# A change to a kernel

A Trainium2 kernel in raw Bass. Each change is traced through the code before it is run; then its result is given, and at the end why.

## The inputs

From the reference program:

~~~python
D_MODEL = 1024
BATCH = 1
SEQ = 1024
DEPTH = 1
GRID_W = 64
CTX_LEN = 256
D_MIX = D_MODEL
D_ATTN = D_MIX // 2
D_POOL = D_MIX - D_ATTN
MLA_HEADS = 4
QK_NOPE_DIM = 128
QK_ROPE_DIM = 64
QK_HEAD_DIM = QK_NOPE_DIM + QK_ROPE_DIM
V_HEAD_DIM = D_ATTN // MLA_HEADS
Q_LORA_RANK = 256
KV_LORA_RANK = 128
ROPE_AXIS_DIM = QK_ROPE_DIM // 2
ROPE_BASE = 10000.0
POOL_WINDOWS = (2, 4, 8, 16)
POOL_GROUPS = len(POOL_WINDOWS)
POOL_GROUP_DIM = D_POOL // POOL_GROUPS
Q_BLOCK = 128
NORM_EPS = 1e-6
OFF_CQ = 0
OFF_CKV = OFF_CQ + Q_LORA_RANK
OFF_KR = OFF_CKV + KV_LORA_RANK
OFF_GA = OFF_KR + QK_ROPE_DIM
OFF_PIN = OFF_GA + D_ATTN
OFF_GP = OFF_PIN + D_POOL
D_IN_PROJ = OFF_GP + D_POOL
DEPTH_2 = 2
N_EVEN = (DEPTH_2 + 1) // 2
N_ODD = DEPTH_2 // 2
CHUNK = 64
EPS = 1e-6
RET_HEADS = 4
RET_DV = D_MODEL // 2 // RET_HEADS
RET_DK = RET_DV
GLA_HEADS = 4
GLA_DV = D_MODEL // 2 // GLA_HEADS
GLA_DK = GLA_DV // 2
GLA_RANK = 16
GLA_TAU = 16.0
AB_IN = sum(AB_SIZES)
HGRN_DK = 128
def setup_inputs(seed=0):
    out = dict(first_inputs(seed))
    for name, value in second_inputs(seed + 1).items():
        if name != "x":
            out[name + "_2"] = value
    return out
def setup_inputs(seed=0):
    import zlib
    import numpy as np
    out = dict(_drawn_inputs(seed))
    spreads = {}
    factors = {'ctx': 6.634,
     'c_ctx': 3.5,
     'b_mod': 3.04,
     'q_lora_g': 8.0,
     'kv_lora_g': 6.098,
     'q_norm_g': 8.0,
     'k_norm_g': 8.0,
     'pool_scale': 2.733,
     'norm_mix_g_2': 2.807,
     'norm_ffn_g_2': 7.829,
     'final_norm_g_2': 8.098,
     'gla_b_a2_2': 3.723,
     'ret_norm_g_2': 21.721,
     'gla_norm_g_2': 8.0,
     'hgrn_lb_logits_2': 7.348,
     'hgrn_norm_g_2': 24.822}
    for name, (base, spread) in spreads.items():
        noise = np.random.default_rng([zlib.crc32(name.encode()), seed]).standard_normal(out[name].shape)
        drawn = base * np.exp(spread * noise) if base else spread * noise
        out[name] = __import__('jax').numpy.asarray(drawn.astype(out[name].dtype))
    for name, factor in factors.items():
        out[name] = (out[name] * factor).astype(out[name].dtype)
    return out
~~~

## The kernel

This version passes the check below. Parts that the changes do not touch are left out, as marked.

~~~python
import math
from contextlib import ExitStack, contextmanager
import numpy as np
import concourse.bass as bass
from concourse import mybir
P = 128
F32 = mybir.dt.float32
I32 = mybir.dt.int32
U32 = mybir.dt.uint32
ALU = mybir.AluOpType
ACT = mybir.ActivationFunctionType
AX = mybir.AxisListType
ds = bass.ds
D = 1024
T = 1024
CTX = 256
NT = T // P
NC_T = CTX // P
KD = D // P
HEADS = 4
NOPE, ROPE = 128, 64
QK = NOPE + ROPE
LORA_Q, LORA_KV = 256, 128
LR = LORA_Q + LORA_KV + ROPE
KEYS = T + CTX
NK = KEYS // P
# ... lines 27 to 29 left out
NE = 8
# ... lines 31 to 44 left out
def shape_constants():
# ... lines 46 to 48 left out
    n = ROPE // 4
# ... lines 50 to 54 left out
    out["axial"] = np.stack([np.cos(ang), np.sin(ang) * sign]).astype(f)
# ... lines 56 to 75 left out
class Arena:
    def __init__(self, tensor):
        self.t = tensor
    def at(self, off, *shape):
        n = math.prod(shape)
        ap = self.t[:, off:off + n]
        if len(shape) == 2:
            return ap.rearrange("p (a b) -> p a b", a=shape[0])
        if len(shape) == 3:
            return ap.rearrange("p (a b c) -> p a b c", a=shape[0], b=shape[1])
        return ap
def cols(v):
    return v.rearrange("(k p) -> p k", p=P)
def rows(v, n=P):
    return v.rearrange("(a n) -> a n", a=1).broadcast_to([n, v.shape[0]])
def credit(eng, sem, n):
    eng.nop().then_inc(sem, n)
def norm_stage(nc, g, name, src, n, eps_d, dst, scale, shift=None, rows_out=None):
    ss, sq, rs = g.small.at(0, 16), g.small.at(16, 16), g.small.at(32, 16)
    junk, xs = g.scratch.at(0, D), g.scratch.at(D, 2, D)
    with stage(nc, name, "squares", "root", "rstd", "xs", "tr", "ev", "sh", "r0", "r1") as (block, squares, root, rstd, xs_ready, tr_done, ev_done, shifted, r0, r1):
# ... lines 97 to 109 left out
        def _(act):
            with act.Fori(0, n) as t:
                nc.scalar.activation(junk, src[:, ds(t, 1), :].rearrange("p a d -> p (a d)"), ACT.Square, accum_out=ss[:, ds(t, 1)]).then_inc(squares, 1)
                act.drain()
            nc.scalar.activation(sq[:, 0:n], ss[:, 0:n], ACT.Sqrt, scale=1.0 / D, bias=g.eps[:, 0:1]).then_inc(root, 1)
        @block.vector
        def _(dve):
            dve.wait_ge(root, 1)
            nc.vector.reciprocal(rs[:, 0:n], sq[:, 0:n]).then_inc(rstd, 1)
            with dve.Fori(0, n // 2) as i:
                for b in range(2):
                    dve.wait_ge(tr_done, i * 2 + (b + 3))
                    nc.vector.tensor_tensor(dst[:, :, ds((i * 2 + b) * P, P)],
                                            g.ps[:, 2 * b:2 * b + 2, :].rearrange("p a (k t) -> p (a k) t", t=P),
                                            scale.unsqueeze(2).broadcast_to([P, KD, P]), ALU.mult).then_inc(ev_done, 1)
                    if shift is not None:
                        dve.drain()
                        nc.vector.tensor_tensor(dst[:, :, ds((i * 2 + b) * P, P)], dst[:, :, ds((i * 2 + b) * P, P)],
                                                shift.unsqueeze(2).broadcast_to([P, KD, P]), ALU.add).then_inc(shifted, 1)
        @block.gpsimd
        def _(pool):
            credit(pool, tr_done, 2)
            pool.wait_ge(rstd, 1)
            with pool.Fori(0, n // 2) as i:
                for b in range(2):
# ... lines 135 to 137 left out
                    nc.gpsimd.tensor_tensor(xs[:, b, :], src[:, ds(i * 2 + b, 1), :].rearrange("p a d -> p (a d)"),
                                            rs[:, ds(i * 2 + b, 1)].broadcast_to([P, D]), ALU.mult).then_inc(xs_ready, 1)
# ... lines 140 to 225 left out
def front_stage(nc, g, I):
    A = g.arena
# ... lines 228 to 232 left out
    wm, wmg = [A.at(16448 + 2048 * k, 2048) for k in range(KD)], [A.at(16448 + 1024 * k, 1024) for k in range(KD)]
    ctx, x = A.at(32832, NC_T, D), A.at(39872, NT, D)
    stacked, cs, others = A.at(34880, P), A.at(35008, KD, 32), A.at(35264, P)
    xs = [A.at(8192 + 1024 * b, D) for b in range(2)]
    junk_l = A.at(15872, LORA_Q + LORA_KV)
# ... lines 238 to 250 stand in the diff
    vectors = [I["b_mod"].rearrange("a d -> (a d)"), I["norm_g"].rearrange("a d -> (a d)"),
               I["q_lora_g"].rearrange("a d -> (a d)"), I["kv_lora_g"].rearrange("a d -> (a d)"),
               I["norm_mix_g_2"].rearrange("a d -> (a d)"), I["norm_ffn_g_2"].rearrange("a d -> (a d)"),
               I["hgrn_lb_logits_2"].rearrange("a d -> (a d)"), I["gla_b_a2_2"].rearrange("a d -> (a d)"),
               I["q_norm_g"].rearrange("a d -> (a d)")[0:NOPE], I["k_norm_g"].rearrange("a d -> (a d)")[0:NOPE]]
    F_ORDER = (3, 2, 1, 0)
    FILL = 2 * NT
    def tile_of(t):
        return x[:, t, :] if t < NT else ctx[:, t - NT, :]
    def norm_of(t):
        return ht_x[:, :, t * P:(t + 1) * P] if t < NT else ht_c[:, :, (t - NT) * P:(t - NT + 1) * P]
    def fills(i):
        before = [min(FILL, n + n // 2) for n in (i, i + 1)]
        return range(before[0], before[1] if i < NK else FILL)
# ... lines 265 to 276 stand in the diff
                src = I["x"].rearrange("a t d -> (a t) d")[t * P:(t + 1) * P, :] if t < NT else I["ctx"].rearrange("a t d -> (a t) d")[(t - NT) * P:(t - NT + 1) * P, :]
                sp.dma_start(tile_of(t), src).then_inc(x_in[t], 16)
            sp.dma_start(g.ident, I["ident"]).then_inc(cvec, 16)
            sp.dma_start(stacked[0:8, :], I["c"].rearrange("a (k p) -> (a k) p", p=P)).then_inc(cvec, 16)
            sp.dma_start(stacked[8:16, :], I["c_ctx"].rearrange("(k p) -> k p", p=P)).then_inc(cvec, 16)
            for k in range(KD):
                sp.dma_start(wm[k], w_mod[k][:, 0:2048]).then_inc(m_in[k], 16)
# ... lines 284 to 287 left out
            for t in range(2, NK):
# ... lines 289 to 292 left out
            for i in range(2):
                sp.dma_start(g.axial[:, i, :, :], I["axial"][i].rearrange("(t p) r -> p t r", p=P)).then_inc(axial, 16)
            sp.dma_start(g.tri, I["before"]).then_inc(axial, 16)
            sp.wait_ge(xs_made, 6)
            sp.dma_start(wq, I["w_uq"].rearrange("a (k p) n -> p (a k) n", p=P)).then_inc(w_q, 16)
            sp.dma_start(wkv, I["w_ukv"].rearrange("a p n -> p (a n)")).then_inc(w_q, 16)
            sp.dma_start(rope_g[0], rows(I["q_norm_g"].rearrange("a n -> (a n)")[NOPE:QK])).then_inc(w_q, 16)
            sp.dma_start(rope_g[1], rows(I["k_norm_g"].rearrange("a n -> (a n)")[NOPE:QK])).then_inc(w_q, 16)
            sp.wait_ge(x_tr, NK)
# ... lines 302 to 319 stand in the diff
            for n, f in enumerate(F_ORDER):
                if n:
                    sp.wait_ge(pooled, n)
                sp.dma_start(inv, rows(I["inv_count"][f])).then_inc(inv_in, 16)
            sp.wait_ge(br_in, 32)
        @block.tensor
        def _(pe):
# ... lines 327 to 341 left out
            def turn_latents(t):
                pe.wait_ge(lat_made, t + 1)
                if t:
                    pe.wait_ge(lat_taken, t)
                for k in range(3):
                    last = nc.tensor.transpose(g.ps[:, 3, k * P:(k + 1) * P], lr[:, t, k * P:(k + 1) * P], g.ident)
# ... lines 348 to 356 stand in the diff
                            nc.tensor.matmul(g.ps[:, 4 + h, 0:384], lat[:, k, :], wq[:, k, h * 384:(h + 1) * 384], start=(k == 0), stop=(k == 1))
                for h in range(2):
                    last = nc.tensor.matmul(g.ps[:, 6 + h, :], lat[:, 2, :], wkv[:, h * 512:(h + 1) * 512], start=True, stop=True)
# ... lines 360 to 365 stand in the diff
                    for h in range(2):
                        last = nc.tensor.transpose(g.ps[:, 5 + 2 * a, h * P:(h + 1) * P], rop[a].rearrange("p h r -> p (h r)")[:, h * P:(h + 1) * P], g.ident)
                last.then_inc(h_tr, 1)
            def filler(j):
                t, half = j % NT, j // NT
                if t == 0:
                    pe.wait_ge(w_gp if half else w_ga, 16)
                if j < 2:
                    pe.wait_ge(g_row, 1)
                else:
                    pe.wait_ge(fill_taken, j - 1)
                for k in range(KD):
                    last = nc.tensor.matmul(g.ps[:, j % 2, :], ht_x[:, k, t * P:(t + 1) * P], (w1 if half else w0)[:, k, :], start=(k == 0), stop=(k == KD - 1))
                last.then_inc(fill, 1)
# ... lines 380 to 382 left out
            for k in range(KD):
                pe.wait_ge(m_in[k], 16)
# ... lines 385 to 399 left out
            for t in range(NK):
                if t == NK - 1:
                    turn_latents(0)
                low_rank(t)
                if t + 2 < NK:
# ... lines 405 to 418 left out
                    for h in range(2):
                        last = nc.tensor.matmul(g.ps[:, h, :], g.ones, gate_cols[:, 4 * h:4 * h + 4, :].rearrange("p k n -> p (k n)"), start=True, stop=True)
                    last.then_inc(gate_done, 1)
            pe.wait_ge(w_q, 64)
# ... lines 423 to 435 stand in the diff
                f = F_ORDER[n]
                pe.wait_ge(pooled, n + 1)
                if n == 0:
                    pe.wait_ge(w_p_made, 1)
                    pe.wait_ge(lat_taken, NK)
                else:
                    pe.wait_ge(y_taken, n)
                for t in range(NT):
                    last = nc.tensor.matmul(g.ps[:, 2 + t // 4, (t % 4) * P:(t % 4 + 1) * P], pt[:, f, PAD // 2 + t * P:PAD // 2 + (t + 1) * P], wp[:, f, :], start=True, stop=True)
                last.then_inc(y_done, 1)
            pe.wait_ge(w_pin, 16)
            for n, f in enumerate(F_ORDER):
                for h in range(2):
                    i = 2 * n + h
                    if i < 2:
                        pe.wait_ge(fill_taken, FILL)
                    else:
                        pe.wait_ge(pin_taken, i - 1)
                    for k in range(KD):
                        last = nc.tensor.matmul(g.ps[:, h, :], w0[:, k, f * P:(f + 1) * P], ht_x[:, k, h * 512:(h + 1) * 512], start=(k == 0), stop=(k == KD - 1))
                    last.then_inc(pin, 1)
# ... lines 457 to 460 left out
        def _(dve):
            V = nc.vector
            V.memset(cs, 0.0).then_inc(first, 1)
            V.memset(g.zeros, 0.0)
            V.memset(g.eps[:, 0:1], EPS)
# ... lines 466 to 472 left out
            def scaled(t):
                dve.wait_ge(root, t + 1)
                V.reciprocal(rs[:, t:t + 1], sq[:, t:t + 1])
                dve.drain()
                V.tensor_scalar(xs[t % 2], tile_of(t), rs[:, t:t + 1], None, ALU.mult).then_inc(xs_made, 1)
            def modulated(t):
                b, j = 2 + 2 * (t % 2), int(t >= NT)
                dve.wait_ge(x_tr, t + 1)
                V.tensor_tensor(norm_of(t), g.ps[:, b:b + 2, :].rearrange("p a (k t) -> p (a k) t", t=P), g.a1[:, j, :].unsqueeze(2).broadcast_to([P, KD, P]), ALU.mult)
                dve.drain()
                V.tensor_tensor(norm_of(t), norm_of(t), g.b1[:, j, :].unsqueeze(2).broadcast_to([P, KD, P]), ALU.add).then_inc(ht_made, 1)
# ... lines 484 to 488 left out
            V.tensor_tensor(g.mod[:, 0:16, :].rearrange("p (j m) i -> p j m i", m=4), g.ps[:, 1, :].rearrange("p (m j q) -> p j m q", m=4, j=4)[:, :, :, 0:2],
                            g.b_mod[:, 0:16].rearrange("p (j m) -> p j m", m=4).unsqueeze(3).broadcast_to([P, 4, 4, 2]), ALU.add)
# ... lines 491 to 495 left out
            for t in range(NK):
                modulated(t)
                if t + 2 < NK:
# ... lines 499 to 502 left out
                if t == 5:
# ... lines 504 to 507 left out
                    V.tensor_tensor(gate_cols, g.ident.unsqueeze(1).broadcast_to([P, KD, P]), g.mod[:, 16:24, 0].unsqueeze(2).broadcast_to([P, KD, P]), ALU.mult).then_inc(g_cols, 1)
# ... lines 509 to 511 left out
            def latents(t):
                dve.wait_ge(lr_made, t + 1)
                V.reciprocal(lrs[:, t, :], lsq[:, t, :])
                dve.drain()
                V.tensor_scalar(lr[:, t, 0:LORA_Q], lr[:, t, 0:LORA_Q], lrs[:, t, 0:1], None, ALU.mult)
                V.tensor_scalar(lr[:, t, LORA_Q:LORA_Q + LORA_KV], lr[:, t, LORA_Q:LORA_Q + LORA_KV], lrs[:, t, 1:2], None, ALU.mult).then_inc(lat_made, 1)
            def take_latents(t):
                dve.wait_ge(lat_tr, t + 1)
# ... lines 520 to 550 stand in the diff
                if t < NT:
                    V.tensor_copy(g.qr.rearrange("p h (q s) -> p s h q", s=NT)[:, t, :, :], g.ps[:, 5, 0:2 * P].rearrange("p (h t) -> p h t", h=2))
                V.tensor_copy(g.kr[:, :, t * P:(t + 1) * P], g.ps[:, 7, 0:2 * P].rearrange("p (h t) -> p h t", h=2)).then_inc(rope_taken, 1)
            latents(0)
            take_latents(0)
# ... lines 556 to 577 stand in the diff
                if n == 0:
                    dve.wait_ge(br_in, 32)
                to = g.br[:, :, 512 + f * P:512 + (f + 1) * P]
                V.tensor_tensor(to, to, g.ps[:, 2:4, :].rearrange("p a (t n) -> p (a t) n", n=P), ALU.mult).then_inc(y_taken, 1)
            for i, f in enumerate(F_ORDER):
                u, width = pt[:, f, :], WINDOWS[f]
                dve.wait_ge(pin_taken, 2 * (i + 1))
# ... lines 585 to 596 left out
                V.tensor_tensor(u[:, PAD // 2:PAD // 2 + T], mean, u[:, PAD // 2:PAD // 2 + T], ALU.subtract).then_inc(pooled, 1)
# ... lines 598 to 601 left out
        def _(act):
# ... lines 603 to 609 left out
            act.wait_ge(first, 1)
            nc.scalar.activation(cs[:, :, 0:2].rearrange("p k j -> p j k"), g.vec[:, 0:16].rearrange("p (j k) -> p j k", j=2), ACT.Silu).then_inc(cs_made, 1)
            act.wait_ge(was_set, 1)
            def square(t):
                act.wait_ge(x_in[t], 16)
                if t >= 2:
                    act.wait_ge(x_tr, t - 1)
                nc.scalar.activation(xs[t % 2], tile_of(t), ACT.Square, accum_out=ss[:, t:t + 1])
                act.drain()
                nc.scalar.activation(sq[:, t:t + 1], ss[:, t:t + 1], ACT.Sqrt, scale=1.0 / D, bias=g.eps[:, 0:1]).then_inc(root, 1)
            def take_low_rank(t):
# ... lines 621 to 623 left out
                nc.scalar.activation(junk_l[:, 0:LORA_Q], bank[:, 0:LORA_Q], ACT.Square, scale=LORA_Q ** -0.5, accum_out=lss[:, t, 0:1])
                nc.scalar.activation(junk_l[:, LORA_Q:LORA_Q + LORA_KV], bank[:, LORA_Q:LORA_Q + LORA_KV], ACT.Square, scale=LORA_KV ** -0.5, accum_out=lss[:, t, 1:2])
                act.drain()
                nc.scalar.activation(lsq[:, t, :], lss[:, t, :], ACT.Sqrt, bias=g.eps[:, 0:1]).then_inc(lr_made, 1)
            square(0)
            square(1)
            square(2)
            for t in range(NK):
                take_low_rank(t)
# ... lines 633 to 641 stand in the diff
                nc.scalar.activation(vals[1][:, :, 0:NOPE], kv[:, :, 0:NOPE], ACT.Copy)
                nc.scalar.activation(vals[1][:, :, NOPE:QK], lr[:, t, LORA_Q + LORA_KV:LR].unsqueeze(1).broadcast_to([P, HEADS, ROPE]), ACT.Copy)
                nc.scalar.activation(g.v[:, t, :].rearrange("p (h n) -> p h n", h=HEADS), kv[:, :, NOPE:NOPE + P], ACT.Copy).then_inc(qk_taken, 1)
                act.drain()
                for a in ((0, 1) if t < NT else (1,)):
                    for h in range(HEADS):
                        nc.scalar.activation(junk_h[:, h, :], vals[a][:, h, :], ACT.Square, accum_out=hss[:, a, h:h + 1])
                    act.drain()
                first_of = 0 if t < NT else 1
                nc.scalar.activation(hsq[:, first_of:2, :], hss[:, first_of:2, :], ACT.Sqrt, scale=1.0 / QK, bias=g.eps[:, 0:1]).then_inc(h_root, 1)
            def take_nope(t):
                act.wait_ge(h_tr, t + 1)
                if t < NT:
                    nc.scalar.activation(g.qt.rearrange("p h (q s) -> p s h q", s=NT)[:, t, :, :], g.ps[:, 4, :].rearrange("p (h t) -> p h t", h=HEADS), ACT.Copy, scale=g.head_g[:, 0:1])
# ... lines 656 to 671 stand in the diff
                for h in range(2):
                    act.wait_ge(pin, 2 * i + h + 1)
                    nc.scalar.activation(pt[:, f, PAD // 2 + h * 512:PAD // 2 + (h + 1) * 512], g.ps[:, h, :], ACT.Copy).then_inc(pin_taken, 1)
def attention_stage(nc, g, x, w_out):
    scale = QK ** -0.5
    units = [(h, t) for h in range(HEADS) for t in range(NT)]
    N = len(units)
    pieces = [(0, 4), (4, 8), (8, 10)]
    mx, nm, sm, ri = (g.small.at(4 * i, 2) for i in range(4))
    with stage(nc, "attn", "sc", "max", "neg", "exp", "tr", "ev", "pv", "rec", "o", "x") as (block, sc, maxed, neg, exped, tr_done, ev_done, pv, rec, o_done, x_in):
        @block.sync
        def _(sp):
            for b in range(2):
                sp.dma_start(g.w[b], w_out(b)).then_inc(g.early[b], 16)
            sp.dma_start(g.x, x).then_inc(x_in, 16)
            sp.wait_ge(x_in, 16)
            sp.dma_start(g.y_dram.rearrange("(p a) (b c) -> p (a b) c", p=P, c=ZERO_W), g.zeros.unsqueeze(1).broadcast_to([P, SLOTS // P * D // ZERO_W, ZERO_W])).then_inc(g.y_cleared, 16)
        @block.tensor
        def _(pe):
# ... lines 691 to 708 left out
            def values(u, i):
# ... lines 710 to 714 left out
                for k in range(a, b):
                    last = nc.tensor.matmul(g.ps[:, 7, 0:P], g.ptb[:, k * P:(k + 1) * P], g.v[:, k, h * P:(h + 1) * P], start=(k == 0), stop=(k == NK - 1))
# ... lines 717 to 729 left out
        def _(dve):
            def head(u):
# ... lines 732 to 737 left out
                nc.vector.tensor_scalar(nm[:, b:b + 1], mx[:, b:b + 1], -scale, None, ALU.mult).then_inc(neg, 1)
            head(0)
            for u in range(N):
# ... lines 741 to 749 left out
                nc.vector.reciprocal(ri[:, b:b + 1], sm[:, b:b + 1])
# ... lines 751 to 755 left out
        def _(act):
            for u in range(N):
# ... lines 758 to 761 left out
                nc.scalar.activation(g.p[:, b, :], g.ps[:, 3 * b:3 * b + 3, :].rearrange("p a n -> p (a n)")[:, 0:KEYS], ACT.Exp,
                                     bias=nm[:, b:b + 1], scale=scale, accum_out=sm[:, b:b + 1]).then_inc(exped, 1)
# ... lines 764 to 839 left out
def swiglu_up_stage(nc, g, name, xt, w_gate, w_up, out, n_f, tmp):
# ... lines 841 to 843 left out
    with stage(nc, name, "w0", "w1", "mm", "sg", "hv") as (block, w0, w1, mm, silu, hidden):
# ... lines 845 to 871 left out
        def _(act):
            with act.Fori(0, n_f // 2) as i:
                for j in range(4):
                    act.wait_ge(mm, i * 4 + (j + 1))
                    act.wait_ge(hidden, i * 4 + (j + 1))
                    nc.scalar.activation(tmp[:, j, :], g.ps[:, 2 * j, :], ACT.Silu).then_inc(silu, 1)
# ... lines 878 to 884 left out
def mixer_zero_stage(nc, g, I):
    A = g.arena
    w = I["ab_w_in_2"].rearrange("a k n -> (a k) n")
    w_ab = I["ab_w_out_2"].rearrange("a k n -> (a k) n")
    F, H, L, HALF = 2, HEADS, NLEV - 1, P // 2
    S = L + 2
# ... lines 891 to 904 left out
    m1, m2 = A.at(48640, 512), A.at(41216, 512)
# ... lines 906 to 910 left out
    tables_of = g.axial.rearrange("p a t r -> p (a t r)")
# ... lines 912 to 917 left out
    eg = [g.small.at(2 * b, F) for b in range(2)]
    ss, sq, rs = g.small.at(8, 8), g.small.at(16, 8), g.small.at(24, 8)
    ss1, sq1, rs1 = g.small.at(32, 1), g.small.at(33, 1), g.small.at(34, 1)
    qdec, kdec, norm_r, norm_g, posc = g.small.at(40, H), g.small.at(44, H), g.small.at(48, 1), g.small.at(49, 1), g.small.at(56, NT)
# ... lines 922 to 941 left out
    BA, BQK, DECAY, ROT, BVAL = 8, 10, 18, 22, 38
    names = ("consts", "pos_in", "w0", "w1", "wg0", "wg1", "wo0", "wo1", "mm", "v_taken", "ba_taken", "b_taken", "zed", "ln_made", "la_made",
             "floated", "pos_tr", "angles", "tables", "rot_taken", "rotated", "turned", "tr_taken",
# ... lines 945 to 948 left out
    with stage(nc, "m0", *names) as (block, consts, pos_in, w0, w1, wg0, wg1, wo0, wo1, mm, v_taken, ba_taken, b_taken, zed, ln_made, la_made,
                                     floated, pos_tr, angles, tables, rot_taken, rotated, turned, tr_taken,
# ... lines 951 to 957 left out
        def _(sp):
# ... lines 959 to 968 left out
            sp.dma_start(freq, rows(I["inv_freq"])).then_inc(pos_in, 16)
# ... lines 970 to 999 left out
            for s in range(24):
# ... lines 1001 to 1006 left out
                if 8 <= s < 16:
                    sp.wait_ge(rotated, s + 1)
# ... lines 1009 to 1031 left out
        def _(pe):
# ... lines 1033 to 1052 left out
            def turn(s):
                pe.wait_ge(rotated, s + 1)
# ... lines 1055 to 1216 left out
        def _(dve):
# ... lines 1218 to 1258 left out
            for s in range(16):
                x4 = g.ps[:, (ROT + s) % 6, :].rearrange("p (a f) -> p a f", f=64)
# ... lines 1261 to 1263 left out
                V.tensor_tensor(m2.rearrange("p (a f) -> p a f", f=64), x4, g.axial[:, 1, s % 8, :].unsqueeze(1).broadcast_to([P, 8, 64]), ALU.mult).then_inc(rot_taken, 1)
# ... lines 1265 to 1273 left out
                V.tensor_tensor(rh, rh, (qdec if s < 8 else kdec).unsqueeze(2).broadcast_to([P, H, P]), ALU.mult).then_inc(rotated, 1)
# ... lines 1275 to 1311 left out
            def decays(c):
# ... lines 1313 to 1319 left out
                V.tensor_tensor(ek, G[c % 2][:, :, P - 1:P].broadcast_to([P, F, P]), G[c % 2], ALU.subtract).then_inc(ekd, 1)
# ... lines 1321 to 1326 left out
            def update(c):
# ... lines 1328 to 1337 left out
                for f in range(F):
                    for u in range(2):
                        half, own = slice(64 * u, 64 * u + 64), slice(u * P, (u + 1) * P)
# ... lines 1341 to 1367 left out
            def take_x(t):
                dve.wait_ge(n1t, t + 1)
                V.tensor_tensor(ht[:, :, t * P:(t + 1) * P], g.ps[:, 4:6, :].rearrange("p a (k t) -> p (a k) t", t=P), g.ffn_g[:, 0:8].unsqueeze(2).broadcast_to([P, KD, P]), ALU.mult).then_inc(ht_taken, 1)
# ... lines 1371 to 1430 left out
        def _(act):
# ... lines 1432 to 1454 left out
            for i in range(8):
# ... lines 1456 to 1458 left out
                nc.scalar.activation(bqs[i % 2], g.ps[:, (BQK + i) % 6, :], ACT.Copy, scale=64 ** -0.5 if i < 4 else 1.0).then_inc(b_taken, 1)
                if i == 1:
                    act.wait_ge(angles, 1)
                    nc.scalar.activation(g.axial[:, 0, :, :], rc, ACT.Sin)
                    nc.scalar.activation(g.axial[:, 1, :, :], ang, ACT.Sin).then_inc(tables, 1)
            for i in range(4):
# ... lines 1465 to 1471 left out
                nc.scalar.activation(ua[i % 2], ua[i % 2], ACT.Ln, bias=1.0).then_inc(ln_made, 1)
# ... lines 1473 to 1476 left out
            def exps(c, m):
                lev = level(c, m)
                act.wait_ge(diff, lev + 1)
                nc.scalar.activation(e[lev % 2], e[lev % 2], ACT.Exp, scale=1.0 / 16).then_inc(ex, 1)
            def chunk_exps(c):
# ... lines 1482 to 1486 left out
                nc.scalar.activation(eq[c % 2], G[c % 2], ACT.Exp, scale=1.0 / 16).then_inc(e1, 1)
                act.wait_ge(ekd, c + 1)
                nc.scalar.activation(ek, ek, ACT.Exp, scale=1.0 / 16).then_inc(ek_exp, 1)
# ... lines 1490 to 1509 left out
            for c in range(NT + 2):
# ... lines 1511 to 1517 left out
                if before:
                    nc.scalar.activation(sq, ss, ACT.Sqrt, scale=1.0 / P, bias=g.eps[:, 0:1]).then_inc(root, 1)
                if last_but:
                    nc.scalar.activation(sq1, ss1, ACT.Sqrt, scale=1.0 / D, bias=g.eps[:, 0:1]).then_inc(root1, 1)
# ... lines 1522 to 1528 left out
                if before:
# ... lines 1530 to 1533 left out
                    nc.scalar.activation(ot[:, 4:8, :], g.ps[:, 5, :].rearrange("p (f n) -> p f n", n=P), ACT.Copy, scale=norm_g).then_inc(ot_ready, 1)
                if now:
                    exps(c, 4)
                    exps(c, 5)
                    for n in range(2):
# ... lines 1539 to 1541 left out
                        nc.scalar.activation(gate[c % 2][:, n * 512:(n + 1) * 512], g.ps[:, 6 + n, :], ACT.Silu).then_inc(gate_made, 1)
# ... lines 1543 to 1550 left out
    A = g.arena
# ... lines 1552 to 1600 left out
def mixer_one_stage(nc, g, I):
    A = g.arena
# ... lines 1603 to 1605 left out
    S = L + 2
# ... lines 1607 to 1649 left out
    with stage(nc, "m1", *names) as (block, const_in, ht_out, wg0, wg1, w0, w1, wc0, wc1, mm, bound, bounds, ln1, y_made, f_taken, ln2, lf_made,
# ... lines 1651 to 1656 left out
        q_in, v_in, h_in, x_in, x_stored = (q_in0, q_in1), (v_in0, v_in1), (h_in0, h_in1), (x_in0, x_in1), (x_st0, x_st1)
        first_col = (D, D + 512, 0, 512, 2 * D, 2 * D + 512)
        @block.sync
        def _(sp):
# ... lines 1661 to 1668 left out
            for n in range(6):
# ... lines 1670 to 1696 left out
                if n == 3:
# ... lines 1698 to 1700 left out
                    for c in range(2):
                        sp.dma_start(q[c], g.q_dram[c]).then_inc(q_in[c], 16)
                        sp.dma_start(hc[c], g.ht_dram[c]).then_inc(h_in[c], 16)
                        sp.dma_start(x[c], g.x_dram[c * P:(c + 1) * P, :]).then_inc(x_in[c], 16)
# ... lines 1705 to 1708 left out
            for c in range(NT + 2):
# ... lines 1710 to 1715 left out
                if t >= 0:
# ... lines 1717 to 1720 left out
                    if c < NT:
                        sp.wait_ge(x_stored[t % 2], 16 * (t // 2 + 1))
                        sp.dma_start(x[c % 2], g.x_dram[c * P:(c + 1) * P, :]).then_inc(x_in[c % 2], 16)
# ... lines 1724 to 1878 left out
        def _(dve):
# ... lines 1880 to 1896 left out
            def pick(c, i):
# ... lines 1898 to 1903 left out
                if i < 2:
                    V.copy_predicated(st[:, 4 * i:4 * i + 4, :], mask[:, 0:P].unsqueeze(1).broadcast_to([P, 4, P]), g.ps[:, n % 2, :].rearrange("p (h i) -> p h i", i=P)).then_inc(picked, 1)
# ... lines 1906 to 1918 left out
            def last_decays(c):
                if c:
                    dve.wait_ge(trk, c)
                V.tensor_tensor(ek, Gk[c % 2], G[c % 2][:, :, P - 1:P].broadcast_to([P, F, P]), ALU.add).then_inc(ekd, 1)
# ... lines 1923 to 1947 left out
            def residual(t, n):
                dve.wait_ge(co_done, 2 * t + n + 1)
                dve.wait_ge(x_in[t % 2], 16 * (t // 2 + 1))
# ... lines 1951 to 1971 left out
            V.tensor_tensor(wr, wr, g.ffn_g[:, 8:16].unsqueeze(2).broadcast_to([P, KD, NE]), ALU.mult).then_inc(wr_made, 1)
# ... lines 1973 to 2066 left out
        def _(act):
# ... lines 2068 to 2103 left out
            nc.scalar.activation(lc, lb_, ACT.Ln, bias=1.0).then_inc(bound, 1)
            act.wait_ge(bounds, 1)
            def log_a(i):
# ... lines 2107 to 2114 left out
                nc.scalar.activation(u1[h], u1[h], ACT.Ln, bias=1.0).then_inc(ln1, 1)
            def log_b(i):
# ... lines 2117 to 2124 left out
                nc.scalar.activation(u2[h], u2[h], ACT.Ln, bias=1.0).then_inc(ln2, 1)
# ... lines 2126 to 2130 left out
            for i in range(16):
# ... lines 2132 to 2134 left out
                nc.scalar.activation(qo[i % 4], g.ps[:, i % 8, :], ACT.Silu).then_inc(q_taken, 1)
            exps(0, 1)
            for c in range(NT + 2):
# ... lines 2138 to 2144 left out
                if before:
                    nc.scalar.activation(sq, ss, ACT.Sqrt, scale=1.0 / P, bias=g.eps_q[:, 0:1]).then_inc(root, 1)
                if last_but:
                    nc.scalar.activation(sq3, ss3, ACT.Sqrt, scale=1.0 / D, bias=g.eps[:, 0:1]).then_inc(root3, 1)
# ... lines 2149 to 2155 left out
                if before:
# ... lines 2157 to 2159 left out
                    nc.scalar.activation(ot, g.ps[:, 4:6, :].rearrange("p a (f n) -> p (a f) n", n=P), ACT.Copy, scale=norm_col).then_inc(ot_ready, 1)
# ... lines 2161 to 2165 left out
                if now:
                    exps(c, 5)
                    for n in range(2):
# ... lines 2169 to 2171 left out
                        nc.scalar.activation(gate[c % 2][:, n * 512:(n + 1) * 512], g.ps[:, 6 + n, :], ACT.Silu).then_inc(gate_made, 1)
# ... lines 2173 to 2183 left out
    A = g.arena
# ... lines 2185 to 2192 left out
def router_stage(nc, g, I):
    S = g.scratch
# ... lines 2195 to 2200 left out
    iota8, cnt, nu, cum, first = S.at(608, NE), S.at(616, NE), S.at(624, NE), S.at(632, NE), S.at(640, NE)
# ... lines 2202 to 2206 left out
    with stage(nc, "route", "exp", "top", "cnt", "tab", "pos", "iota", "zero", "scat", "done", "ids") as (block, exped, topped, counted, tabled, placed, iotas, zeroed, scattered, done, ids):
# ... lines 2208 to 2240 left out
        def _(dve):
# ... lines 2242 to 2270 left out
            step(v.scalar_tensor_tensor(tmp[:, 0, :], first, float(UNIT), cnt, ALU.mult, ALU.add))
            step(v.tensor_tensor(row2, row, tmp[:, 0, :].unsqueeze(1).broadcast_to([P, MAX_UNITS, NE]), ALU.mult))
            step(v.tensor_reduce(cnt_u, row2, AX.X, ALU.add))
            step(v.scalar_tensor_tensor(cnt_u, iu, -float(UNIT), cnt_u, ALU.mult, ALU.add))
            step(v.tensor_tensor(past, cnt_u.unsqueeze(2).broadcast_to([P, MAX_UNITS, UNIT // GRAIN - 1]), steps_of.unsqueeze(1).broadcast_to([P, MAX_UNITS, UNIT // GRAIN - 1]), ALU.is_gt))
# ... lines 2276 to 2282 left out
            step(v.scalar_tensor_tensor(ex, first.unsqueeze(1).broadcast_to([P, NT, NE]), float(UNIT), g.ps[:, 1, 0:NT * NE].rearrange("p (t e) -> p t e", e=NE), ALU.mult, ALU.add))
# ... lines 2284 to 2288 left out
def expert_stage(nc, g, I, A):
# ... lines 2290 to 2304 left out
    with stage(nc, "moe", *sems) as (block, u0, u1, d0, d1, ix, xgot, x_turned, xt_ready, up_done, silu, hidden, dn_done, yt_ready, y_turned, yg_ready, y_out, zeroed):
# ... lines 2306 to 2343 left out
        def _(dve):
            n = units(dve)
            def take_x(u, b):
                dve.wait_ge(x_turned, u * 4 + (b + 5))
                nc.vector.tensor_tensor(xt.rearrange("p k (t b) -> p b k t", b=4)[:, b], g.ps[:, 2 * (b % 2):2 * (b % 2) + 2, :].rearrange("p a (k t) -> p (a k) t", t=P),
                                        g.ffn_g[:, 8:16].unsqueeze(2).broadcast_to([P, KD, P]), ALU.mult).then_inc(xt_ready, 1)
# ... lines 2350 to 2373 left out
        def _(act):
# ... lines 2375 to 2378 left out
            with act.Fori(0, n) as u:
                with act.Fori(0, EF_T // 2) as i:
                    for b in range(2):
                        act.wait_ge(up_done, u * EF_T + i * 2 + (b + 4))
                        act.wait_ge(hidden, u * EF_T + i * 2 + (b + 1))
                        nc.scalar.activation(sg[:, b, :], g.ps[:, 2 * b, :], ACT.Silu).then_inc(silu, 1)
# ... lines 2385 to 2461 left out
def combine_stage(nc, g, I, out, A):
# ... lines 2463 to 2467 left out
    ss, sq, rs = g.small.at(0, NT), g.small.at(16, NT), g.small.at(32, NT)
    with stage(nc, "comb", "x", "y0", "y1", "y2", "y3", "sum", "root", "res", "out") as (block, x_in, y0, y1, y2, y3, summed, root, ready, stored):
        y_in = (y0, y1, y2, y3)
        @block.sync
        def _(sp):
            sp.dma_start(x, g.x_dram.rearrange("(t p) d -> p t d", p=P)).then_inc(x_in, 16)
            sp.dma_start(grow, rows(I["final_norm_g_2"])).then_inc(x_in, 16)
# ... lines 2475 to 2487 left out
        def _(dve):
            dve.wait_ge(x_in, 32)
# ... lines 2490 to 2494 left out
            def scale(t):
                dve.wait_ge(root, t + 1)
                nc.vector.reciprocal(rs[:, t:t + 1], sq[:, t:t + 1])
# ... lines 2498 to 2500 left out
            for t in range(NT):
                if t + 1 < NT:
                    add(t + 1)
                scale(t)
        @block.scalar
        def _(act):
            for t in range(NT):
                act.wait_ge(summed, t + 1)
                nc.scalar.activation(junk, x[:, t], ACT.Square, accum_out=ss[:, t:t + 1])
                act.drain()
                nc.scalar.activation(sq[:, t:t + 1], ss[:, t:t + 1], ACT.Sqrt, scale=1.0 / D, bias=g.eps[:, 0:1]).then_inc(root, 1)
def experts(nc, g, I, out):
    A = g.arena
# ... lines 2514 to 2519 left out
def first_block(nc, g, I):
    A = g.arena
    g.qt, g.qr = A.at(16448, HEADS, T), A.at(20544, 2, T)
    g.kt, g.kr, g.v = A.at(22592, HEADS, KEYS), A.at(27712, 2, KEYS), A.at(30272, NK, 512)
# ... lines 2524 to 2536 left out
def Arena_at(arena, off):
    a = Arena(arena.t[:, off:])
    return a
def program(nc, I, out):
    with ExitStack() as cx:
        def sb(name, *shape, dt=F32):
            return cx.enter_context(nc.sbuf_tensor(name, [P, *shape], dt))
        g = Places()
        arena = sb("arena", 49600)
        g.arena = Arena(arena)
        psum = cx.enter_context(nc.psum_tensor("psum", [P, 8, 512], F32))
        g.ps = psum
        g.ident = sb("ident", P)[:, :]
        g.tri = sb("tri", P)[:, :]
        g.ones = sb("ones", P)[:, :]
        g.eps = sb("eps", 1)
        g.small = Arena(sb("small", 96))
        g.vec = sb("vec", VECS)[:, :]
        g.b_mod, g.norm_g, g.lora_g = g.vec[:, 16:40], g.vec[:, 40:48], g.vec[:, 48:51]
        g.mix_g, g.ffn_g, g.lb, g.ba2, g.head_g = g.vec[:, 51:67], g.vec[:, 67:83], g.vec[:, 83:99], g.vec[:, 99:101], g.vec[:, 101:103]
        g.mod = sb("mod", 24, 2)[:, :, :]
        g.a1, g.b1 = sb("a1", 2, KD)[:, :, :], sb("b1", 2, KD)[:, :, :]
        g.gate_row = sb("gate_row", D)[:, :]
        g.axial = sb("axial", 2, NT, ROPE)[:, :, :, :]
        g.norm_row = sb("norm_row", QK)[:, :]
        g.qs = sb("qs", 1)[:, :]
        g.mark = sb("mark", 3)[:, :]
        g.early, g.n_early = [nc.alloc_semaphore(f"early{b}") for b in range(2)], [0, 0]
        g.moved = [nc.alloc_semaphore("moved_x_out")]
        g.eps_q = sb("eps_q", 1)
        g.lg = sb("lg", NT, NE)[:, :, :]
        g.ln_lb, g.ln_1lb = sb("ln_lb", KD)[:, :], sb("ln_1lb", KD)[:, :]
        g.pos, g.gk = sb("pos", NT, 2, dt=U32)[:, :, :], sb("gk", NT, 2)[:, :, :]
        g.tok_ids, g.idx = sb("tok_ids", NT, dt=U32)[:, :], sb("idx", 4, dt=U32)[:, :]
        g.table, g.n_units = sb("table", 1, MAX_UNITS, dt=I32)[:, :, :], sb("n_units", 1, dt=I32)[:, :]
        g.width = sb("width", 1, dt=I32)[:, :]
        g.zeros = sb("zeros", ZERO_W)[:, :]
# ... lines 2574 to 2578 left out
        g.br_dram = nc.dram_tensor("br_dram", (T, D), F32).ap()
# ... lines 2580 to 2590 left out
    arrays, I = {}, {}
# ... lines 2592 to 2594 left out
        I[name] = nc.dram_tensor(f"in_{name}", a.shape, mybir.dt.from_np(a.dtype), kind="ExternalInput").ap()
# ... lines 2596 to 2598 left out
~~~

## The check

Each version is built for the chip and then run in the instruction-level simulator with its race detector on. The run must end, and the outputs must be finite and agree with the reference within bounds. A version can fail by a data race, a semaphore race, a deadlock, NaN or inf, wrong values, a read of memory that it has not written, or a refusal by the build. The simulator fills memory that was never written with NaN and refuses most reads of bytes that still belong to an earlier tile. The race detector takes semaphore waits and drains, with what follows from them, as order. Queue order serves between TensorE's matmuls and transposes, except in the row-tile case below; on another engine it does not order a compute instruction's write after an earlier compute instruction's read, whatever the distance. It also counts as data races, when nothing orders them, two engines on one PSUM bank and 32-partition quadrant, reads included; two matmuls from different row tiles of one tiling mode into one bank and quadrant; and two Pool instructions in which different Q7 cores both read or both write the same 16 partitions, the cores being counted from each operand's start partition. A wait on an engine's compute instruction covers its earlier compute instructions. Most reads of SBUF or PSUM bytes last written under another tensor's name are refused, padding included.

## Change 1, to the kernel above

~~~diff
--- before.py
+++ after.py
@@ -238,13 +238,15 @@
     mod_rows, gate_rows, gate_cols = A.at(48064, 512), A.at(24640, 256), A.at(25088, KD, P)
     lr = A.at(35392, NK, LR)
     wq, wkv = A.at(39872, 2, HEADS * QK), A.at(41408, HEADS * 256)
-    vals = [A.at(42432, HEADS, QK), A.at(43200, HEADS, QK)]
-    rop = [A.at(43968, HEADS, ROPE), A.at(44224, HEADS, ROPE)]
+    vals_of = [[A.at(42432, HEADS, QK), A.at(43200, HEADS, QK)], [A.at(48192, HEADS, QK), A.at(46400, HEADS, QK)]]
+    rop_of = [[A.at(43968, HEADS, ROPE), A.at(44224, HEADS, ROPE)], [A.at(48960, HEADS, ROPE), A.at(49216, HEADS, ROPE)]]
     swp, lat, rope_g = A.at(44480, HEADS, ROPE), A.at(44736, 3, P), [A.at(45120, ROPE), A.at(45184, ROPE)]
-    staged, junk_h = [A.at(45376 + 512 * i, 512) for i in range(4)], A.at(47424, HEADS, QK)
+    turned_r = A.at(47168, HEADS, ROPE)
+    t5 = turned_r.rearrange("p h (x s f) -> p h x s f", x=2, s=2)
+    staged, junk_h = [A.at(45376 + 512 * i, 512) for i in range(2)], A.at(47424, HEADS, QK)
     W = T + PAD
     pt, s2, s4, inv = A.at(12288, 4, W), A.at(43584, W), A.at(44624, W), A.at(45664, T)
-    wp, pscale = A.at(48192, 4, P), A.at(48704, 512)
+    wp, pscale = A.at(47424, 4, P), A.at(47936, 512)
     ss, sq, rs = g.small.at(0, NK), g.small.at(10, NK), g.small.at(20, NK)
     lss, lsq, lrs = g.small.at(30, NK, 2), g.small.at(50, NK, 2), g.small.at(70, NK, 2)
     hss, hsq, hrs = g.small.at(0, 2, HEADS), g.small.at(8, 2, HEADS), g.small.at(16, 2, HEADS)
@@ -265,12 +267,12 @@
     names = ("cvec", "rest", "x0", "x1", "x2", "x3", "x4", "x5", "x6", "x7", "x8", "x9", "m0", "m1", "m2", "m3", "m4", "m5", "m6", "m7", "m_gate", "w_l", "w_ga", "w_gp", "w_pin",
              "w_q", "axial", "w_p", "inv_in", "br_in", "set", "c_tr", "c_made", "cs_made", "r_tr", "r_made", "mm", "rows", "mod_tr", "mods", "g_rows", "g_cols", "g_tr", "g_mm", "g_row", "gate_done",
              "squares", "root", "xs_made", "x_tr", "ht_made", "lr_mm", "lr_made", "lat_made", "lat_tr", "lat_taken", "qk_mm", "qk_taken", "h_root", "vals_made", "h_tr", "nope_taken", "rope_taken",
-             "fill", "fill_taken", "br0", "br1", "br2", "br3", "pin", "pin_taken", "w_p_made", "pooled", "y_done", "y_taken", "first")
+             "fill", "fill_taken", "br0", "br1", "pin", "pin_taken", "w_p_made", "pooled", "y_done", "y_taken", "first")
     with stage(nc, "front", *names) as (block, cvec, rest, x0, x1, x2, x3, x4, x5, x6, x7, x8, x9, m0, m1, m2, m3, m4, m5, m6, m7, m_gate, w_l, w_ga, w_gp, w_pin,
              w_q, axial, w_p, inv_in, br_in, was_set, c_tr, c_made, cs_made, r_tr, r_made, mm, rows_made, mod_tr, mods, g_rows, g_cols, g_tr, g_mm, g_row, gate_done,
              squares, root, xs_made, x_tr, ht_made, lr_mm, lr_made, lat_made, lat_tr, lat_taken, qk_mm, qk_taken, h_root, vals_made, h_tr, nope_taken, rope_taken,
-             fill, fill_taken, br0, br1, br2, br3, pin, pin_taken, w_p_made, pooled, y_done, y_taken, first):
-        x_in, m_in, br_out = (x0, x1, x2, x3, x4, x5, x6, x7, x8, x9), (m0, m1, m2, m3, m4, m5, m6, m7), (br0, br1, br2, br3)
+             fill, fill_taken, br0, br1, pin, pin_taken, w_p_made, pooled, y_done, y_taken, first):
+        x_in, m_in, br_out = (x0, x1, x2, x3, x4, x5, x6, x7, x8, x9), (m0, m1, m2, m3, m4, m5, m6, m7), (br0, br1)
         @block.sync
         def _(sp):
             def load_x(t):
@@ -302,18 +304,18 @@
             sp.dma_start(w0, blocks_of(w, o_ga, 512)(0)).then_inc(w_ga, 16)
             sp.wait_ge(lr_made, NK)
             sp.dma_start(w1, blocks_of(w, o_gp, 512)(0)).then_inc(w_gp, 16)
-            sp.dma_start(wp, I["w_pool"].rearrange("a g c n -> c (a g) n")).then_inc(w_p, 16)
-            sp.dma_start(pscale, rows(I["pool_scale"].rearrange("a n -> (a n)"))).then_inc(w_p, 16)
             for j in range(FILL):
                 t, half = j % NT, j // NT
                 sp.wait_ge(fill_taken, j + 1)
-                sp.dma_start(g.br_dram[t * P:(t + 1) * P, half * 512:(half + 1) * 512], staged[j % 4]).then_inc(br_out[j % 4], 16)
+                sp.dma_start(g.br_dram[t * P:(t + 1) * P, half * 512:(half + 1) * 512], staged[j % 2]).then_inc(br_out[j % 2], 16)
                 if j == NT:
                     sp.wait_ge(fill, NT)
                     sp.dma_start(w0, blocks_of(w, o_pin, 512)(0)).then_inc(w_pin, 16)
-            for i in range(4):
-                sp.wait_ge(br_out[i], 16 * (FILL // 4))
+            for i in range(2):
+                sp.wait_ge(br_out[i], 16 * (FILL // 2))
             sp.wait_ge(h_tr, NK)
+            sp.dma_start(wp, I["w_pool"].rearrange("a g c n -> c (a g) n")).then_inc(w_p, 16)
+            sp.dma_start(pscale, rows(I["pool_scale"].rearrange("a n -> (a n)"))).then_inc(w_p, 16)
             sp.wait_ge(rope_taken, NK)
             for half in (1, 0):
                 sp.dma_start(g.br[:, :, half * 512:(half + 1) * 512], g.br_dram.rearrange("(t p) d -> p t d", p=P)[:, :, half * 512:(half + 1) * 512]).then_inc(br_in, 16)
@@ -348,9 +350,9 @@
                 last.then_inc(lat_tr, 1)
             def products(t):
                 pe.wait_ge(lat_taken, t + 1)
-                if t:
-                    pe.wait_ge(nope_taken, t)
-                    pe.wait_ge(rope_taken, t)
+                if t >= 2:
+                    pe.wait_ge(nope_taken, t - 1)
+                    pe.wait_ge(rope_taken, t - 1)
                 if t < NT:
                     for h in range(2):
                         for k in range(2):
@@ -360,6 +362,11 @@
                 last.then_inc(qk_mm, 1)
             def turn_heads(t):
                 pe.wait_ge(vals_made, t + 1)
+                pe.wait_ge(qk_taken, min(t + 2, NK))
+                vals, rop = vals_of[t % 2], rop_of[t % 2]
+                if t + 1 == NK:
+                    pe.wait_ge(nope_taken, t)
+                    pe.wait_ge(rope_taken, t)
                 for a in ((0, 1) if t < NT else (1,)):
                     for h in range(HEADS):
                         nc.tensor.transpose(g.ps[:, 4 + 2 * a, h * P:(h + 1) * P], vals[a][:, h, 0:NOPE], g.ident)
@@ -423,13 +430,13 @@
             pe.wait_ge(lr_made, NK)
             for i in range(NK + 1):
                 js = list(fills(i))
-                if i:
-                    turn_heads(i - 1)
-                filler(js[0])
                 if i < NK:
                     products(i)
                 if i + 1 < NK:
                     turn_latents(i + 1)
+                filler(js[0])
+                if i:
+                    turn_heads(i - 1)
                 for j in js[1:]:
                     filler(j)
             def pooled_products(n):
@@ -520,31 +527,38 @@
                 if t:
                     dve.wait_ge(qk_mm, t)
                 V.tensor_tensor(lat, g.ps[:, 3, 0:3 * P].rearrange("p (k t) -> p k t", k=3), g.lora_g.unsqueeze(2).broadcast_to([P, 3, P]), ALU.mult).then_inc(lat_taken, 1)
+            def rotated(t):
+                vals, rop = vals_of[t % 2], rop_of[t % 2]
+                dve.wait_ge(qk_taken, t + 1)
+                if t >= 2:
+                    dve.wait_ge(h_tr, t - 1)
+                for a in ((0, 1) if t < NT else (1,)):
+                    r = vals[a][:, :, NOPE:QK]
+                    if t < NT:
+                        r5 = r.rearrange("p h (x s f) -> p h x s f", x=2, s=2)
+                        s5 = swp.rearrange("p h (x s f) -> p h x s f", x=2, s=2)
+                        sin = g.axial[:, 1, t, :].rearrange("p (x s f) -> p x s f", x=2, s=2)
+                        g4 = rope_g[a].rearrange("p (x s f) -> p x s f", x=2, s=2)
+                        V.tensor_tensor(swp, r, rope_g[a].unsqueeze(1).broadcast_to([P, HEADS, ROPE]), ALU.mult)
+                        dve.drain()
+                        V.tensor_tensor(rop[a], swp, g.axial[:, 0, t, :].unsqueeze(1).broadcast_to([P, HEADS, ROPE]), ALU.mult)
+                        for s in range(2):
+                            for i in range(2):
+                                V.tensor_tensor(t5[:, :, i, s, :], s5[:, :, i, 1 - s, :], sin[:, i, s, :].unsqueeze(1).broadcast_to([P, HEADS, 16]), ALU.mult)
+                        dve.drain()
+                        V.tensor_tensor(rop[a], rop[a], turned_r, ALU.add)
+                        dve.drain()
+                    else:
+                        V.tensor_tensor(rop[a], r, rope_g[a].unsqueeze(1).broadcast_to([P, HEADS, ROPE]), ALU.mult)
             def heads(t):
                 both = (0, 1) if t < NT else (1,)
+                vals, rop = vals_of[t % 2], rop_of[t % 2]
                 dve.wait_ge(h_root, t + 1)
                 V.reciprocal(hrs[:, both[0]:2, :], hsq[:, both[0]:2, :])
                 dve.drain()
                 for a in both:
-                    r = vals[a][:, :, NOPE:QK]
-                    V.tensor_tensor(vals[a], vals[a], hrs[:, a, :].unsqueeze(2).broadcast_to([P, HEADS, QK]), ALU.mult)
-                    dve.drain()
-                    if t < NT:
-                        V.tensor_tensor(r, r, rope_g[a].unsqueeze(1).broadcast_to([P, HEADS, ROPE]), ALU.mult)
-                        dve.drain()
-                        r5 = r.rearrange("p h (x s f) -> p h x s f", x=2, s=2)
-                        s5 = swp.rearrange("p h (x s f) -> p h x s f", x=2, s=2)
-                        sin = g.axial[:, 1, t, :].rearrange("p (x s f) -> p x s f", x=2, s=2)
-                        V.tensor_tensor(rop[a], r, g.axial[:, 0, t, :].unsqueeze(1).broadcast_to([P, HEADS, ROPE]), ALU.mult)
-                        for s in range(2):
-                            for i in range(2):
-                                V.tensor_tensor(s5[:, :, i, s, :], r5[:, :, i, 1 - s, :], sin[:, i, s, :].unsqueeze(1).broadcast_to([P, HEADS, 16]), ALU.mult)
-                        dve.drain()
-                        last = V.tensor_tensor(rop[a], rop[a], swp, ALU.add)
-                        if a == 0:
-                            dve.drain()
-                    else:
-                        last = V.tensor_tensor(rop[a], r, rope_g[a].unsqueeze(1).broadcast_to([P, HEADS, ROPE]), ALU.mult)
+                    V.tensor_tensor(vals[a][:, :, 0:NOPE], vals[a][:, :, 0:NOPE], hrs[:, a, :].unsqueeze(2).broadcast_to([P, HEADS, NOPE]), ALU.mult)
+                    last = V.tensor_tensor(rop[a], rop[a], hrs[:, a, :].unsqueeze(2).broadcast_to([P, HEADS, ROPE]), ALU.mult)
                 last.then_inc(vals_made, 1)
             def take_rope(t):
                 dve.wait_ge(h_tr, t + 1)
@@ -556,22 +570,23 @@
             dve.wait_ge(w_q, 64)
             dve.wait_ge(axial, 48)
             for i in range(NK + 1):
-                if i:
-                    take_rope(i - 1)
                 if i + 1 < NK:
                     latents(i + 1)
                     take_latents(i + 1)
-                if i == 1:
-                    dve.wait_ge(w_p, 32)
-                    V.tensor_tensor(wp, wp, pscale.rearrange("p (g n) -> p g n", g=4), ALU.mult).then_inc(w_p_made, 1)
+                if i < NK:
+                    rotated(i)
+                if i:
+                    take_rope(i - 1)
                 if i < NK:
                     heads(i)
+            dve.wait_ge(w_p, 32)
+            V.tensor_tensor(wp, wp, pscale.rearrange("p (g n) -> p g n", g=4), ALU.mult).then_inc(w_p_made, 1)
             dve.wait_ge(fill, FILL)
             V.memset(pt[:, :, 0:PAD // 2], 0.0)
             V.memset(pt[:, :, PAD // 2 + T:W], 0.0)
             dve.wait_ge(nope_taken, NK)
-            for i in range(4):
-                dve.wait_ge(br_out[i], 16 * (FILL // 4))
+            for i in range(2):
+                dve.wait_ge(br_out[i], 16 * (FILL // 2))
             def branch(n):
                 f = F_ORDER[n]
                 dve.wait_ge(y_done, n + 1)
@@ -633,9 +648,10 @@
                 if t + 3 < NK:
                     square(t + 3)
             def take_products(t):
+                vals = vals_of[t % 2]
                 act.wait_ge(qk_mm, t + 1)
-                if t:
-                    act.wait_ge(h_tr, t)
+                if t >= 2:
+                    act.wait_ge(h_tr, t - 1)
                 if t < NT:
                     nc.scalar.activation(vals[0].rearrange("p (a h) n -> p a (h n)", a=2), g.ps[:, 4:6, 0:384], ACT.Copy)
                 kv = g.ps[:, 6:8, :].rearrange("p a (h n) -> p (a h) n", h=2)
@@ -656,16 +672,16 @@
                 nc.scalar.activation(g.kt[:, :, t * P:(t + 1) * P], g.ps[:, 6, :].rearrange("p (h t) -> p h t", h=HEADS), ACT.Copy, scale=g.head_g[:, 1:2]).then_inc(nope_taken, 1)
             def take_filler(j):
                 act.wait_ge(fill, j + 1)
-                if j >= 4:
-                    act.wait_ge(br_out[j % 4], 16 * (j // 4))
-                nc.scalar.activation(staged[j % 4], g.ps[:, j % 2, :], ACT.Silu).then_inc(fill_taken, 1)
+                if j >= 2:
+                    act.wait_ge(br_out[j % 2], 16 * (j // 2))
+                nc.scalar.activation(staged[j % 2], g.ps[:, j % 2, :], ACT.Silu).then_inc(fill_taken, 1)
             for i in range(NK + 1):
                 js = list(fills(i))
+                if i < NK:
+                    take_products(i)
+                take_filler(js[0])
                 if i:
                     take_nope(i - 1)
-                take_filler(js[0])
-                if i < NK:
-                    take_products(i)
                 for j in js[1:]:
                     take_filler(j)
             for i, f in enumerate(F_ORDER):
~~~

### Trace

1. The hunks, in the diff's order.
 - Places: `vals_of` and `rop_of` become two pairs each (new words 48192, 46400, 48960, 49216). `turned_r` is at 47168, `staged` falls from four slots to two, `wp` and `pscale` move to 47424 and 47936. The line `hss, hsq, hrs = g.small.at(0, 2, HEADS), ...` is context and keeps one copy.
 - Semaphores: `br2` and `br3` go.
 - SP: `wp` and `pscale` loads move behind `h_tr` NK; `br_out` index is mod 2.
 - PE: `products` waits one trip further back; `turn_heads` gains waits; the loop order becomes products, latents, filler, heads.
 - DVE: `rotated` is split from `heads`; the loop is reordered; the `wp` scaling moves after it.
 - ACT: `take_products` waits `h_tr` t-1 instead of t; two staging slots; products come before the nope copies.

2. Space. `staged` covers 45376 to 46400, `vals_of[1][1]` 46400 to 47168, `turned_r` to 47424, `junk_h` to 48192, `vals_of[1][0]` to 48960, and the two `rop` to 49216 and 49472. The arena is 49600 words, so nothing runs past it and these do not overlap. `wp` and `pscale` (47424 to 48448) lie over `junk_h` and part of `vals_of[1][0]`. Their load follows `sp.wait_ge(h_tr, NK)`; that implies `vals_made` 10, hence `h_root` 10, so the ACT squares and the PE reads are over. Closed.

3. Staging. NT = 8 and FILL = 16. `take_filler(2)` waits `br_out[0]` 16, `take_filler(15)` waits `br_out[1]` 16*7 = 112. Each slot has one DMA in flight, and the finals wait 128. The Trainium skill's page on DMA says only the full 16 means landed; here each wait is for a full multiple with none later in flight. No fault.

4. Does the new order deadlock? `fills(i)` gives 0; 1,2; 3; 4,5; and so on, ending with 15 for i = 10, so `js[0]` always exists. Trip i = 0: `products(0)` needs `lat_taken` 1, made before the loop. DVE then does `latents(1)`, PE `turn_latents(1)`, DVE `take_latents(1)` with `qk_mm` 1. Trip i = 5: `products(5)` needs `nope_taken` 4 and `rope_taken` 4, from `take_nope(3)` and `take_rope(3)` in trip 4. `turn_heads(4)` needs `vals_made` 5 (trip 4) and `qk_taken` 6, from ACT's `take_products(5)`, which needs `qk_mm` 6 and `h_tr` 4. Trip 10: `turn_heads(9)` needs `qk_taken` min(11, 10) = 10 and `nope_taken`, `rope_taken` 9, which trip 9 gives. `w_p` is loaded after `h_tr` 10 and the DVE waits for it only after its loop. All are met.

5. PSUM banks 4 to 7. `products(t)` writes them, ACT reads them, `qk_taken` t+1 precedes `turn_heads(t-1)` into the same banks, and its readers finish before `products(t+1)` through `nope_taken` t and `rope_taken` t. ACT's nope reads are banks 4 and 6, DVE's rope reads 5 and 7, so they do not collide. Bank 3 keeps its `lat_taken` wait. Closed by those waits.

6. Buffers `vals` and `rop`. `take_products(2)` overwrites pair 0 after `h_tr` 1, that is after `turn_heads(0)`, which follows `vals_made` 1. That covers DVE's `rotated(0)` and `heads(0)`. `rotated(2)` also waits `h_tr` 1. ACT squares and DVE `rotated` both only read `vals`; DVE writes its nope part after `h_root` t+1. Fine.

7. Inside `rotated`: `swp` written, drain, read into `rop` and `turned_r`, drain, add, drain. For a = 1 the rewrites of `swp` and `turned_r` follow drains. For t = 8 and 9 there is no drain after `rop`, but `heads` drains after its reciprocal. The gain multiplies before the swap, and the head scale commutes with the rotation, so the values agree. `r5` and `g4` are unused.

8. The small statistics stay single while products now run a trip ahead. `hss`: ACT's squares of t+1 overwrite what Sqrt(t) read; `take_products(t+1)` has `act.drain()` between, after the `qk_taken` copy. That one closes.

9. `hsq`: ACT writes it in `nc.scalar.activation(hsq[:, first_of:2, :], ...)`; DVE reads it in `V.reciprocal(hrs[:, both[0]:2, :], hsq[:, both[0]:2, :])` in `heads(t)`. Does anything place `heads(t)`'s read before Sqrt(t+1)? Formerly `take_products(t+1)` waited `h_tr` t+1, so `turn_heads(t)`, so `vals_made` t+1, so the reciprocal. Now it waits `h_tr` t only, which reaches `vals_made` t, that is `heads(t-1)`.

10. Other routes for t = 0: `take_products(1)` waits only `qk_mm` 2 (`t >= 2` is false). `products(1)` waits `lat_taken` 2, incremented by `take_latents(1)` in DVE trip 0, ahead of `rotated(0)` and `heads(0)`. The filler on PE depends on ACT alone. So nothing reaches `heads(0)`.
 For t = 4: `take_products(5)` waits `qk_mm` 6 and `h_tr` 4. `products(5)` waits `lat_taken` 6 (`take_latents(5)`, DVE trip 4), `nope_taken` 4 and `rope_taken` 4. The latter is `take_rope(3)` in DVE trip 4, placed before `heads(4)`. The preceding `turn_heads(3)` waited `vals_made` 4, that is `heads(3)`. The latest DVE instruction reached is `take_rope(3)`; the reciprocal of `heads(4)` comes after it in the queue.
 For t = 8: `take_products(9)` reaches `take_rope(7)`, again before `heads(8)`.

11. Can the forward wait help? `heads(t)` waits `h_root` t+1, which orders Sqrt(t) before the read, but a count of t+2 also passes it, so it does not hold ACT. The overview of the Trainium skill says engines run in parallel and synchronise only through semaphores. `take_products` and `products` are printed in full where waits stand, so no unseen line adds one. The write of `hsq` at `g.small` 8 to 16 for t+1 and the DVE read for t are unordered.

12. Forecast. Deadlock, space, PSUM and staging close. The unordered pair on `hsq` stands from the first trip through t = 8, on every schedule as an ordering fact, and a race detector that counts only waits and drains should report it before any value is compared. A data race is the expected first failure.

Verdict before the run: it fails with a data race (chance of passing: 6 in 100).

### Result

The version failed with a data race.

~~~text
PsumBankConflict: PSUM bank conflict (core 0): PE WRITE(psum) and the earlier Activation READ(psum) both use PSUM bank 4, partitions 0-31, and nothing orders them: the earlier instruction is Activation instruction #72 and engine PE is only synchronized with Activation instructions through #71.
Prior Instruction I-1604 : ACT Activation wait:S[front_qk_mm]>=1 out=[dt.float32@arena_set+42432:[[49600, 128], [1, 768]]] in=[dt.float32@psum_set+2048:[[4096, 128], [512, 2], [1, 384]], 0, 1, 0] func=ActivationFunctionType.Copy 
Current Instruction I-463 :  PE Matmult wait:S[front_lat_taken]>=2 out=[dt.float32@psum_set+2048:[[4096, 128], [1, 384]]] in=[dt.float32@arena_set+39872:[[49600, 128], [1, 384]], dt.float32@arena_set+44736:[[49600, 128], [1, 128]]] start_tensor_calc=True stop_tensor_calc=False tile_size=(128, 128) tile_position=(0, 0) 
~~~

## Trying a fix

The message pairs PE's first matmul of `products(1)`, wait `lat_taken` 2, writing bank 4, with Activation #72, the query copy of `take_products(0)`, wait `qk_mm` 1; PE knows Activation only through #71. The diff's `if t >= 2:` drops the former waits for t = 1, and `lat_taken` 2 comes from `take_latents(1)`, which needs only `qk_mm` 1, so PE can write banks 4 to 7 under that read. Step 5 closed these banks without trying t = 1. From t = 2 on, `turn_heads(t - 2)` has already waited `qk_taken` t. A repair needs `qk_taken` t in `products`; restoring the old waits would undo the lead. Steps 9 to 11 also hold: Sqrt(t) needs `vals_made` t before rewriting `hsq`, placed there so copies and squares still run ahead.

~~~diff
--- before.py
+++ after.py
@@ -351,4 +351,6 @@
             def products(t):
                 pe.wait_ge(lat_taken, t + 1)
+                if t:
+                    pe.wait_ge(qk_taken, t)
                 if t >= 2:
                     pe.wait_ge(nope_taken, t - 1)
@@ -664,4 +666,6 @@
                         nc.scalar.activation(junk_h[:, h, :], vals[a][:, h, :], ACT.Square, accum_out=hss[:, a, h:h + 1])
                     act.drain()
+                if t:
+                    act.wait_ge(vals_made, t)
                 first_of = 0 if t < NT else 1
                 nc.scalar.activation(hsq[:, first_of:2, :], hss[:, first_of:2, :], ACT.Sqrt, scale=1.0 / QK, bias=g.eps[:, 0:1]).then_inc(h_root, 1)
~~~

`qk_taken` t puts every copy of `take_products(t-1)` before the next writes of banks 4 to 7; `vals_made` t puts the reciprocal of `heads(t-1)` before Sqrt(t). Neither wait closes a cycle: `heads(t-1)` stands in trip t-1 and needs only `h_root` t and products and transposes of that trip or earlier. No space is added. The risk left is an overlap of the new places with buffers defined in left-out lines, or another ordering that the first message hid. Chance of passing: 83 in 100.

The patched version passed the check.

The patched version passed, not run on a chip. The patch cures the fault; the run tested neither hunk alone. It gives up some overlap: Sqrt(t), and ACT's later work, waits for `heads(t-1)`. "needs only `qk_mm` 1" is false: `take_latents(1)` also waits `lat_tr` 2, which no product copy feeds. "restoring the old waits would undo the lead" understates it: `products(1)` would wait for `turn_heads(0)`, queued behind it on PE, a deadlock. "needs only `h_root` t and products and transposes of that trip or earlier" is too narrow: that trip also waits `qk_taken` t, and from t = 3 on `turn_heads(t-2)` stands behind fillers that wait for `fill_taken`; ACT issues all of these before Sqrt(t), so there is still no cycle. "the next writes of banks 4 to 7" fits t = 1 alone: from t = 2 on those are the writes of `turn_heads(t-2)`, which its own `qk_taken` t orders.

## Why change 1 failed

The rule, from the check and the Trainium skill's page on PSUM: two engines on one bank and quadrant must be ordered. Before the change, `nope_taken` 1 ordered these lines, since ACT issued `take_nope(0)` after `take_products(0)` then too. That page says a TensorE write meeting a ScalarE read raises PSUM_COLLISION and mostly corrupts the read, so a run on the chip can give wrong data when the two overlap (not run).

The trace in hindsight. The forecast of a data race was right, but by another pair than the message's: steps 9 to 11 rest it on `hsq`.

Step 5 is false. It says "its readers finish before `products(t+1)` through `nope_taken` t" and "Closed by those waits", but for t = 0, `products(1)` has neither wait, since `t >= 2` is false. Step 12 repeats it: "Deadlock, space, PSUM and staging close"; PSUM does not. Step 10 names the wait of `products(1)` but does not carry it back to the banks. Its "The filler on PE depends on ACT alone" is not exact, since `filler(0)` also waits `w_ga`, a load from SP, and `g_row`, which left-out lines set; neither can wait for `heads(0)`, since before the change `filler(0)` stood ahead of `products(0)` on PE and that version passed, so the step's conclusion stands.

The `hsq` argument holds on the printed lines: `take_products(t+1)` never reaches the reciprocal of `heads(t)`. No run reported that pair: the message stops at the banks, and the patched version orders both at once, through `vals_made` t for `hsq`.

To carry over. When a wait is relaxed from `if t:` to `if t >= 2:` on buffers that gain a second copy, list what stayed single (PSUM banks, small statistics), and run trip 1 by hand, where the relaxed wait is absent altogether.
